# A change to a kernel

A Trainium2 kernel in Tile for eight cores. Each change is traced through the code before it is run; then its result is given, and at the end why.

## The inputs

From the reference program:

~~~python
D_MODEL = 1024
BATCH = 1
SEQ = 512
DEPTH = 2
GRID_W = 64
CTX_LEN = 256
HEAD_DIM = 64
MIX_WIDTH = D_MODEL
ATT_WIDTH = MIX_WIDTH // 2
RET_WIDTH = MIX_WIDTH // 4
FOURIER_WIDTH = MIX_WIDTH - ATT_WIDTH - RET_WIDTH
ATT_Q_HEADS = ATT_WIDTH // HEAD_DIM
ATT_KV_HEADS = ATT_Q_HEADS // 4
ATT_GROUP = ATT_Q_HEADS // ATT_KV_HEADS
KV_WIDTH = ATT_KV_HEADS * HEAD_DIM
WINDOW = 128
BLOCK = 128
RET_HEADS = RET_WIDTH // HEAD_DIM
RET_CHUNK = 128
FOURIER_GROUPS = 4
FOURIER_DIM = FOURIER_WIDTH // FOURIER_GROUPS
PROJ_SIZES = (ATT_WIDTH, KV_WIDTH, KV_WIDTH, RET_WIDTH, RET_WIDTH, RET_WIDTH, RET_WIDTH, RET_WIDTH, FOURIER_WIDTH)
PROJ_WIDTH = ATT_WIDTH + 2 * KV_WIDTH + 5 * RET_WIDTH + FOURIER_WIDTH
D_FF = 4 * D_MODEL
N_MOD = 6
ROPE_BASE = 10000.0
EPS = 1e-6
NEG_INF = -1e30
kernel_name = 'hybrid_parallel_heads_dit_block'
_drawn_inputs = setup_float32
def setup_float32(seed: int = 0) -> dict:
    key = jax.random.key(0)
    ks = jax.random.split(key, 20)
    f32 = jnp.float32
    def nrm(k, shape, scale):
        return jax.random.normal(k, shape, f32) * scale
    base_logit = jnp.asarray(np.log(2.0 ** (5 + np.arange(RET_HEADS)) - 1.0), f32)
    return {
        'x': nrm(ks[0], (BATCH, SEQ, D_MODEL), 1.0),
        'c': nrm(ks[1], (BATCH, D_MODEL), 1.0),
        'ctx': nrm(ks[2], (BATCH, CTX_LEN, D_MODEL), 1.0),
        'c_ctx': nrm(ks[3], (D_MODEL,), 1.0),
        'w_mod': nrm(ks[4], (DEPTH, D_MODEL, N_MOD * D_MODEL), 0.5 * D_MODEL ** -0.5),
        'b_mod': nrm(ks[5], (DEPTH, N_MOD * D_MODEL), 0.01),
        'norm1_g': 1.0 + nrm(ks[6], (DEPTH, D_MODEL), 0.01),
        'norm2_g': 1.0 + nrm(ks[7], (DEPTH, D_MODEL), 0.01),
        'w_in': nrm(ks[8], (DEPTH, D_MODEL, PROJ_WIDTH), D_MODEL ** -0.5),
        'w_out': nrm(ks[9], (DEPTH, MIX_WIDTH, D_MODEL), MIX_WIDTH ** -0.5),
        'q_norm_g': 1.0 + nrm(ks[10], (DEPTH, HEAD_DIM), 0.01),
        'k_norm_g': 1.0 + nrm(ks[11], (DEPTH, HEAD_DIM), 0.01),
        'attn_sink': nrm(ks[12], (DEPTH, ATT_Q_HEADS), 0.5),
        'ret_decay_logit': base_logit[None, None, :] + nrm(ks[13], (DEPTH, 2, RET_HEADS), 0.1),
        'ret_gn_g': 1.0 + nrm(ks[14], (DEPTH, RET_WIDTH), 0.01),
        'fourier_w': nrm(ks[15], (DEPTH, FOURIER_GROUPS, FOURIER_DIM, FOURIER_DIM), FOURIER_DIM ** -0.5),
        'w_ff1': nrm(ks[16], (DEPTH, D_MODEL, D_FF), D_MODEL ** -0.5),
        'w_ff2': nrm(ks[17], (DEPTH, D_FF, D_MODEL), D_FF ** -0.5),
    }
def setup_float32(seed=0):
    import zlib
    import numpy as np
    out = dict(_drawn_inputs(seed))
    spreads = {}
    factors = {'norm1_g': 8.0,
     'norm2_g': 8.0,
     'q_norm_g': 8.0,
     'k_norm_g': 8.0,
     'attn_sink': 8.0,
     'ret_gn_g': 8.0}
    for name, (base, spread) in spreads.items():
        noise = np.random.default_rng([zlib.crc32(name.encode()), seed]).standard_normal(out[name].shape)
        drawn = base * np.exp(spread * noise) if base else spread * noise
        out[name] = jnp.asarray(drawn.astype(out[name].dtype))
    for name, factor in factors.items():
        out[name] = (out[name] * factor).astype(out[name].dtype)
    return out
def setup_inputs():
    return {k: jnp.asarray(v).astype(jnp.bfloat16) for k, v in setup_float32(0).items()}
~~~

## The kernel

This version passes the check below. Parts that the changes do not touch are left out, as marked.

~~~python
import contextlib
import numpy as np
import ml_dtypes
import concourse.bass as bass
from concourse import mybir
ACT = mybir.ActivationFunctionType
OP = mybir.AluOpType
AX = mybir.AxisListType
BF = mybir.dt.bfloat16
F32 = mybir.dt.float32
ALL = ("core_a", "core_b", "hbm")
GROUPS = [list(range(8))]
# ... lines 13 to 61 left out
    big[1, 512:640] = 1.0
    def dft(n):
        a = 2 * np.pi * (np.outer(np.arange(n), np.arange(n)) % n) / n
        return np.cos(a) / np.sqrt(n), np.sin(a) / np.sqrt(n)
    lc, ls = dft(512)
    xc, xs = dft(256)
    dc, ds = dft(64)
    fl = np.stack([lc.reshape(4, 128, 512), ls.reshape(4, 128, 512)], 0).transpose(2, 0, 1, 3).reshape(128, -1)
    fx = np.stack([xc.reshape(2, 128, 256), xs.reshape(2, 128, 256)], 0).transpose(2, 0, 1, 3).reshape(128, -1)
    fd = np.concatenate([dc, -ds], 1)
    b = ml_dtypes.bfloat16
    return dict(
        rope=rope.astype(np.float32),
        dec=dec.astype(np.float32),
        big=big.astype(b),
        fl=fl.astype(b),
        fx=fx.astype(b),
        fd=fd.astype(b),
    )
# ... lines 81 to 99 stand in the diff
            for it in insts:
                tc.add_manual_dep(
                    dma.ins,
                    it.ins.name,
                    mybir.DependencyInfo(mybir.DependencyClass.Sync, mybir.DependencyReason.DATA),
                    reason="pace loads",
                )
    def bcast(ap, shape):
        return ap.to_broadcast(shape)
    with contextlib.ExitStack() as es:
        cp = es.enter_context(tc.sbuf_pool(name="consts", bufs=1))
        wp = es.enter_context(tc.sbuf_pool(name="weights", bufs=1))
        ap_ = es.enter_context(tc.sbuf_pool(name="acts", bufs=1))
        sp2 = es.enter_context(tc.sbuf_pool(name="small", bufs=2))
        up = es.enter_context(tc.sbuf_pool(name="uni", bufs=1))
        u2 = es.enter_context(tc.sbuf_pool(name="uni2", bufs=1))
        pm = es.enter_context(tc.psum_pool(name="pm", bufs=3))
        pv_ = es.enter_context(tc.psum_pool(name="pv", bufs=1))
        pb = es.enter_context(tc.psum_pool(name="pb", bufs=2))
        def mm_tile():
            return pm.tile([128, 512], F32, name="mm")
# ... lines 121 to 124 left out
        at = es.enter_context(tc.sbuf_pool(name="at", bufs=1))
# ... lines 126 to 128 left out
        S.dma_start(out=cvec[:, 0:1], in_=ins["c"].rearrange("b p -> p b"))
        S.dma_start(out=cvec[:, 1:2], in_=ins["c_ctx"].rearrange("(p b) -> p b", b=1))
# ... lines 131 to 134 left out
        ident = big[:, 0:128]
# ... lines 136 to 139 left out
        xloads = [SP.dma_start(out=xt[:, 2 * j : 2 * j + 2, :], in_=xl[:, 2 * j : 2 * j + 2, :]) for j in range(2)]
        vecs = cp.tile([128, 128], BF, name="vecs")
        S.dma_start(out=vecs[0:96, :], in_=ins["b_mod"].rearrange("l (a p) -> (l a) p", p=128))
        S.dma_start(out=vecs[96:112, :], in_=ins["norm1_g"].rearrange("l (a p) -> (l a) p", p=128))
        S.dma_start(out=vecs[112:128, :], in_=ins["norm2_g"].rearrange("l (a p) -> (l a) p", p=128))
        rope = cp.tile([128, 4, 4, 64], F32, name="rope")
        xloads.append(0)
        xloads[2] = SP.dma_start(out=rope[:].rearrange("p a b c -> p (a b c)"), in_=tabs["rope"][:, :])
# ... lines 148 to 179 left out
            t, o = (wmC, b) if l else ((wmA, b) if b < 16 else (wmB, b - 16))
            return t[:, 128 * o : 128 * o + 128]
        ones = cp.tile([128, 128], BF, name="ones")
        V.memset(ones[:], 1.0 / 1024)
        epst = cp.tile([128, 1], F32, name="epst")
        V.memset(epst[:], EPS)
        eps64 = cp.tile([128, 1], F32, name="eps64")
        V.memset(eps64[:], 64 * EPS)
        one1 = cp.tile([128, 1], F32, name="one1")
        V.memset(one1[:], 1.0)
        def exchange(*xs):
            with tc.collective(replica_groups=GROUPS, shared_outs=[x[0] for x in xs], sems=len(xs)) as cc:
                incs = []
                for sem, (dst, src, kw) in zip(cc.sems, xs):
                    incs.append(cc.remote_dma_broadcast_einops(dst, src, remote_sem=sem, **kw))
                for sem, inc, x in zip(cc.sems, incs, xs):
                    cc.wait_inc(sem, inc, acquire=[x[0]])
        AG = dict(repeat="R p f -> S p R f")
# ... lines 198 to 203 stand in the diff
                T.matmul(ps[:], lhsT=ident, rhs=rhs, start=True, stop=True)
        wsend = up.tile([128, 8, 512], BF, name="wsend0", offset=16384)
        win = wp.tile([128, 8, 512], BF, name="win")
        def spread_win(wloc, wsend, engs):
            def grp(ap, d):
                n = ap.shape[1] // 64
                return bcast(ap.rearrange("p (h e) -> p h e", e=64).unsqueeze(2), [128, n, d, 64])
            def out4(c, d):
                return wsend[:, :, c : c + 64].rearrange("p (h d) e -> p h d e", d=d)
            ops = [
                (out4(256, 4), grp(wloc[:, 512:640], 4)),
                (out4(384, 4), grp(wloc[:, 640:768], 4)),
                (wsend[:, :, 0:64], wloc[:, 0:512].rearrange("p (h e) -> p h e", e=64)),
                (out4(64, 2), grp(wloc[:, 768:1024], 2)),
                (out4(320, 2), grp(wloc[:, 1024:1280], 2)),
                (out4(448, 2), grp(wloc[:, 1280:1536], 2)),
                (out4(128, 2), wloc[:, 1536:2048].rearrange("p (d h e) -> p h d e", d=2, h=4)),
                (out4(192, 2), grp(wloc[:, 2048:2304], 2)),
            ]
            r = []
            for i, (o, a) in enumerate(ops):
                e = engs[i % len(engs)]
                r.append((e.copy if e is S else e.tensor_copy)(o, a))
            return r
        spread_win(wloc, wsend, [V])
        ce = cp.tile([128, 2], F32, name="ce")
        sc = cp.tile([128, 2], BF, name="sc")
        S.activation(ce[:], cvec[:], ACT.Exp, scale=-1.0)
        V.tensor_scalar(ce[:], ce[:], 1e30, 1.0, OP.min, OP.add)
        V.reciprocal(ce[:], ce[:])
        V.tensor_tensor(sc[:], ce[:], cvec[:], OP.mult)
        mod = cp.tile([128, 2, 48, 2], F32, name="mod")
        modp0 = cp.tile([128, 32], F32, name="modp0")
# ... lines 237 to 250 stand in the diff
        ssx = cp.tile([128, 6], F32, name="ssx")
        rix = cp.tile([128, 6], F32, name="rix")
        xsq = u2.tile([128, 1024], BF, name="xsq", offset=12288)
        vt_ps = mm_tile()
        vtp = vt_ps[:].bitcast(BF)[:, 0:128]
        T.transpose(vtp, vecs[:], ident)
        vt = cp.tile([128, 128], F32, name="vt")
        V.tensor_copy(vt[:], vtp)
        bmod = vt[:, 0:96].rearrange("p (l b) -> p l b", l=2)
        ng = [vt[:, 96:112].rearrange("p (l b) -> p l b", l=2), vt[:, 112:128].rearrange("p (l b) -> p l b", l=2)]
        def load_x(t0, gate=None):
            for t in (t0, t0 + 1):
                S.activation(xsq[:], xt[:, t, :], ACT.Square, accum_out=ssx[:, t : t + 1])
            S.activation(rix[:, t0 : t0 + 2], ssx[:, t0 : t0 + 2], ACT.Ln, scale=1.0 / 1024, bias=epst[:])
            S.activation(rix[:, t0 : t0 + 2], rix[:, t0 : t0 + 2], ACT.Exp, scale=-0.5)
            for t in (t0, t0 + 1):
# ... lines 267 to 278 stand in the diff
        gain = cp.tile([128, 2, 2, 2, 8], F32, name="gain")
        def make_gain(l, n):
            for s in range(2):
# ... lines 282 to 287 stand in the diff
        def fold_gain(l, engs, streams=(1, 0)):
            r = []
            for s in streams:
                for k in range(8):
                    r.append(engs[s].tensor_scalar(ws[s][:, k, :], win[:, k, :], gain[:, l, 0, s, k : k + 1], None, OP.mult))
            return r
        def fold_shift(l):
            V.tensor_copy(shb[:], mod[:, l, 0:8, :])
            ps = mm_tile()
# ... lines 297 to 303 stand in the diff
            for h in range(2):
                ps = mm_tile()
                pt = ps[:].bitcast(BF)
                for j in range(4):
                    T.transpose(pt[:, 96 * j : 96 * j + 96], xtok[:, 128 * (4 * h + j) : 128 * (4 * h + j) + 128], ident[0:96, 0:96])
                S.copy(xT[:, 4 * h : 4 * h + 4, :].rearrange("p a b -> p (a b)"), pt[:, 0:384])
        GC = cp.tile([128, 5, 2, 128], F32, name="GC")
        GS = cp.tile([128, 4, 2, 128], F32, name="GS")
        def rope_tables(l, eng, gate):
            r = []
            for i in range(2):
                r.append(eng.tensor_copy(GC[:, 4, i, 0:64], qkg8[:, l, i, :]))
                if l == 0:
                    r.append(eng.memset(GC[:, 4, i, 64:128], 1.0 if i == 0 else 0.125))
            for i in range(2):
                g = bcast(qkg8[:, l, i, :].unsqueeze(1), [128, 4, 64])
                r.append(eng.tensor_tensor(GC[:, 0:4, i, 0:64], rope[:, 0, :, :], g, OP.mult))
                r.append(eng.tensor_tensor(GS[:, :, i, 0:64], rope[:, 1, :, :], g, OP.mult))
            if l == 0:
                for i in range(2):
                    mul = 1.0 if i == 0 else 0.125
                    r.append(eng.tensor_scalar(GC[:, 0:4, i, 64:128], rope[:, 2, :, :], mul, None, OP.mult))
                    r.append(eng.tensor_scalar(GS[:, :, i, 64:128], rope[:, 3, :, :], mul, None, OP.mult))
            gate_on(r, gate)
        qkg8 = cp.tile([128, 2, 2, 64], F32, name="qkg8")
        gate_on(G.tensor_copy(qkg8[:, :, 0, :], qkg[:, :, 0, :]), m0r)
        gate_on(G.tensor_scalar(qkg8[:, :, 1, :], qkg[:, :, 1, :], 8.0, None, OP.mult), m0r)
        rope_tables(0, G, m0r)
        lg = cp.tile([128, 2], F32, name="lg")
        lt = cp.tile([128, 2], F32, name="lt")
        D = cp.tile([128, 2, 128], F32, name="D")
        xiT = cp.tile([128, 2, 128], BF, name="xiT")
        wco = cp.tile([128, 2, 6, 6], F32, name="wco")
        wcs = cp.tile([128, 2, 32], BF, name="wcs")
        def decay_consts():
            dl = sml[:, 2:4]
# ... lines 340 to 346 stand in the diff
                G.tensor_tensor(D[:, l, :], D[:, l, :], dec[:, 128:256], OP.mult)
                S.activation(xiT[:, l, :], dec[:, 256:384], ACT.Exp, scale=lg[:, l : l + 1])
                w_ = wco[:, l, :, :].rearrange("p s t -> p (s t)")
                S.activation(w_, dec[:, 384:420], ACT.Exp, scale=lg[:, l : l + 1])
                G.tensor_tensor(w_, w_, dec[:, 420:456], OP.mult)
        def fourier_consts():
            for l in range(2):
                ps = mm_tile()
                T.matmul(ps[:, 0:32], lhsT=fd[:], rhs=fw[:, l, :], start=True, stop=True)
                S.copy(wcs[:, l, :].rearrange("p (j q) -> p j q", j=2), ps[:, 0:32].rearrange("p (q j) -> p j q", j=2))
        sq_last = [None]
        def rms(lo, hi):
            w = hi - lo
            sq = ap_.tile([128, 8, w], BF, name=f"sq{w}")
            if w == 64:
                sq_last[0] = sq[:].rearrange("p b f -> p (b f)")
            S.activation(sq[:], xT[:, :, lo:hi], ACT.Square)
            ps = mm_tile()
            for k in range(8):
                T.matmul(ps[:, 0:w], lhsT=ones[:], rhs=sq[:, k, :], start=(k == 0), stop=(k == 7))
# ... lines 367 to 370 left out
        def norm2(l, s, eng):
# ... lines 372 to 374 left out
            eng.tensor_tensor(xg[:], xT[:, :, lo:hi], bcast(gain[:, l, 1, s, :].unsqueeze(2), [128, 8, w]), OP.mult)
# ... lines 376 to 379 left out
            for h in range(nh):
                a = ap_.tile([128, f, w], BF, name=f"a{s}{h}")
                x_ = xg[:, f * h : f * h + f, :]
                eng.tensor_tensor(x_, x_, bcast(ri[:].unsqueeze(1), [128, f, w]), OP.mult)
                eng.tensor_tensor(a[:], x_, bcast(mod[:, l, 24 + f * h : 24 + f * h + f, s].unsqueeze(2), [128, f, w]), OP.add)
                outs_.append(a)
            return outs_
        def resid(l, m, psv, lo, hi, s):
            tmp = u2.tile([128, 8, 96], F32, name="rtmp", offset=0)
            for f0, f1, apv in psv:
                V.tensor_tensor(tmp[:, f0:f1, lo:hi], apv, bcast(mod[:, l, 8 * m + f0 : 8 * m + f1, s].unsqueeze(2), [128, f1 - f0, hi - lo]), OP.mult)
                V.tensor_tensor(xT[:, f0:f1, lo:hi], xT[:, f0:f1, lo:hi], tmp[:, f0:f1, lo:hi], OP.add)
        wout = wp.tile([128, 10, 1024], BF, name="wout")
        wf1 = wp.tile([128, 8, 512], BF, name="wf1")
        wf2 = wp.tile([128, 4, 1024], BF, name="wf2")
        def load_wout(l):
            w = ins["w_out"][l]
            r = []
            for h in range(2):
                r.append(SP.dma_start(out=wout[0:64, 4 * h : 4 * h + 4, :], in_=w[256 * h : 256 * h + 256, :].rearrange("(R p) o -> p R o", p=64)))
            rv = w[512:768, :].rearrange("(h p) o -> p h o", p=64)
            dv = wout[64:128, 0:8, :].rearrange("p (h d) o -> p h d o", d=2)
            for d in range(2):
                r.append(SP.dma_start(out=dv[:, :, d, :], in_=rv))
            r.append(SP.dma_start(out=wout[:, 8:10, :], in_=w[768:1024, :].rearrange("(p j) o -> p j o", j=2)))
# ... lines 405 to 412 left out
        for l in range(2):
# ... lines 414 to 418 left out
            def inproj(t0, mid=None):
                s = 1 if t0 == 4 else 0
                c0 = 256 if (s == 1 and not need_ctx) else 0
                ps = big_tile()
                for k in range(8):
                    if mid is not None and k in mid:
                        mid[k]()
                    for i in range(2):
                        t = t0 + i
                        first = T.matmul(ps[:, 512 * i + c0 : 512 * i + 512], lhsT=aT[:, k, 128 * t : 128 * t + 128], rhs=ws[s][:, k, c0:512], start=(k == 0), stop=False)
                if l == 0 and t0 == 4:
                    fold_shift(0)
                for i in range(2):
                    last = T.matmul(ps[:, 512 * i + c0 : 512 * i + 512], lhsT=sel[s], rhs=biasr[:, c0:512], start=False, stop=True)
                return ps, last
            def post(t0, ps):
                s = 1 if t0 == 4 else 0
                if s == 1 and not need_ctx:
                    n, g0 = 2, 1
                    pv = ps[:].rearrange("p (i c) -> p i c", c=512)[:, :, 256:512]
                    em_o = etm[:, t0 : t0 + 2, 1, :]
                    qk_o = qkr[:, t0 : t0 + 2, 1, :]
                else:
                    n, g0 = 4, 0
                    pv = ps[:].rearrange("p (n c) -> p n c", c=256)
                    em_o = etm[:, t0 : t0 + 2, :, :].rearrange("p i g c -> p (i g) c")
                    qk_o = qkr[:, t0 : t0 + 2, :, :].rearrange("p i g c -> p (i g) c")
                sqk = sp2.tile([128, 4, 64], F32, name="sqk")
                S.activation(sqk[:, 0:n, :], pv[:, :, 0:64], ACT.Square)
                S.copy(em_o, pv[:, :, 128:256])
                rsq = sp2.tile([128, 4], F32, name="rsq")
                V.tensor_reduce(rsq[:, 0:n], sqk[:, 0:n, :], AX.X, OP.add)
# ... lines 451 to 453 left out
                if s == 0:
                    t3 = sp2.tile([128, 4, 128], F32, name="t3")
                    gc = GC[:, t0 : t0 + 2, :, :].rearrange("p i g c -> p (i g) c")
                    gs = GS[:, t0 : t0 + 2, :, :].rearrange("p i g c -> p (i g) c")
# ... lines 458 to 464 left out
                    for h in range(2):
                        G.tensor_tensor(bo[:, :, h, :], b2[:, :, h, :], b3[:, :, 1 - h, :], OP.add)
                    for h in range(2):
                        V.tensor_tensor(a2[:, :, :, h, :], a2[:, :, :, h, :], a3[:, :, :, 1 - h, :], OP.add)
                    V.tensor_tensor(qk_o[:, :, 0:64], t2[:, :, 0:64], bcast(rsq[:].unsqueeze(2), [128, 4, 64]), OP.mult)
                else:
# ... lines 471 to 473 left out
                    G.tensor_copy(qk_o[:, :, 64:128], tv[:, :, 64:128])
                    V.tensor_tensor(qk_o[:, :, 0:64], tv[:, :, 0:64], bcast(rsq[:, 0:n].unsqueeze(2), [128, n, 64]), OP.mult)
            def transp(t0):
                gl = (1,) if (t0 == 4 and not need_ctx) else (0, 1)
                ps = mm_tile()
                pt = ps[:].bitcast(BF)
                for g in gl:
                    for i in range(2):
                        T.transpose(pt[:, 256 * g + 128 * i : 256 * g + 128 * i + 128], qkr[:, t0 + i, g, :], ident)
                g0 = gl[0]
                def copy():
                    V.tensor_copy(qkT[:, g0:2, 128 * t0 : 128 * t0 + 256], pt[:, 256 * g0 : 512].rearrange("p (g c) -> p g c", c=256))
                return copy
# ... lines 487 to 490 left out
            rgt, ut, vtk, rvt = (etm[:, :, g, 64 * h : 64 * h + 64] for g in range(2) for h in range(2))
            rkt = qkr[:, :, 1, 64:128]
            m1 = ap_.tile([128, 8, 96], BF, name="m1")
            fo = ap_.tile([32, 8, 96], BF, name="fo")
            def to_m1(dst, lat_src, ctx_src, cps):
                cps[0](dst[:, :, 0:64], lat_src.rearrange("p (S f) -> p S f", S=8))
                if need_ctx:
                    cps[1](dst[:, :, 64:96], ctx_src.rearrange("p (S f) -> p S f", S=8))
            z = u2.tile([128, 768], BF, name="z", offset=0)
            fps = {}
            def fourier_lat(t0):
                if t0 == 0:
                    fps[0] = mm_tile()
                ps = fps[0]
                for t in (t0, t0 + 1):
                    for c in range(2):
                        T.matmul(ps[64 * c : 64 * c + 64, :], lhsT=ut[:, t, :], rhs=fl[:, c, t, :], start=(t == 0), stop=(t == 3))
            def fourier_z():
# ... lines 509 to 516 stand in the diff
                pl = mm_tile()
                T.matmul(pl[0:32, 0:512], lhsT=wcs[:, l, :], rhs=z[:, 0:512], start=True, stop=True)
                if need_ctx:
                    pc = mm_tile()
                    T.matmul(pc[0:32, 0:256], lhsT=wcs[:, l, :], rhs=z[:, 512:768], start=True, stop=True)
                def copies():
                    S.copy(fo[:, :, 0:64], pl[0:32, :].rearrange("p (S f) -> p S f", S=8))
                    if need_ctx:
                        S.copy(fo[:, :, 64:96], pc[0:32, 0:256].rearrange("p (S f) -> p S f", S=8))
                return copies
            vz = u2.tile([128, 28, 64], BF, name="vz", offset=1536)
            A = u2.tile([128, 6, 128], BF, name="A", offset=5120)
            rqx = u2.tile([128, 6, 128], BF, name="rqx", offset=6656)
            stb = u2.tile([128, 6, 64], BF, name="stb", offset=8192)
            gg = u2.tile([128, 6, 64], F32, name="gg", offset=8960)
            ge = u2.tile([128, 6, 64], F32, name="ge", offset=10496)
            osq = u2.tile([128, 6, 64], F32, name="osq", offset=12032)
            yb = u2.tile([128, 6, 64], BF, name="yb", offset=13568)
            rvc = u2.tile([128, 6, 64], BF, name="rvc", offset=14336)
            rvm = sp2.tile([128, 6], F32, name="rvm")
            tx = NT
            def ret_center(s0, ns):
                V.tensor_reduce(rvm[:, s0 : s0 + ns], rvt[:, s0 : s0 + ns, :], AX.X, OP.add)
                V.scalar_tensor_tensor(rvc[:, s0 : s0 + ns, :], bcast(rvm[:, s0 : s0 + ns].unsqueeze(2), [128, ns, 64]), -1.0 / 64, rvt[:, s0 : s0 + ns, :], OP.mult, OP.add)
            def ret_vz(eng, s0, ns):
                nt = tx if s0 == 4 else 4
                o = 0 if s0 == 4 else 12 + 4 * s0
                eng.tensor_tensor(
                    vz[:, o : o + ns * nt, :].rearrange("p (s t) e -> p s t e", s=ns),
                    bcast(rvc[:, s0 : s0 + ns, :].unsqueeze(2), [128, ns, nt, 64]),
                    bcast(wco[:, l, s0 : s0 + ns, 0:nt].unsqueeze(3), [128, ns, nt, 64]),
                    OP.mult,
                )
            def ret_states():
                ps = mm_tile()
                for i, s_ in enumerate((4, 5)):
                    T.matmul(ps[64:128, 0 : 64 * tx], lhsT=rkt[:, s_, :], rhs=vz[:, tx * i : tx * i + tx, :].rearrange("p t e -> p (t e)"), start=(i == 0), stop=(i == 1))
                for s_ in range(4):
                    T.matmul(ps[64:128, 0:256], lhsT=rkt[:, s_, :], rhs=vz[:, 12 + 4 * s_ : 16 + 4 * s_, :].rearrange("p t e -> p (t e)"), start=False, stop=(s_ == 3), skip_group_check=True)
                S.copy(stb[64:128, 0:tx, :].rearrange("p t e -> p (t e)"), ps[64:128, 0 : 64 * tx])
            def ret_scores(t0, t1, later=False):
                ps = mm_tile()
                for t in range(t0, t1):
                    T.matmul(ps[:, 128 * (t - t0) : 128 * (t - t0) + 128], lhsT=qkT[64:128, 1, 128 * t : 128 * t + 128], rhs=qkT[64:128, 0, 128 * t : 128 * t + 128], start=True, stop=True)
                n = t1 - t0
                def decay():
                    V.tensor_tensor(A[:, t0:t1, :], ps[:, 0 : 128 * n].rearrange("p (t i) -> p t i", t=n), bcast(D[:, l, :].unsqueeze(1), [128, n, 128]), OP.mult)
                if not later:
                    decay()
                G.tensor_tensor(
                    rqx[64:128, t0:t1, :],
                    qkT[64:128, 0, 128 * t0 : 128 * t1].rearrange("p (t i) -> p t i", t=n),
                    bcast(xiT[64:128, l, :].unsqueeze(1), [64, n, 128]),
                    OP.mult,
                )
                return decay
            def ret_gate1():
                S.activation(ge[:, 0:NT, :], rgt[:, 0:NT, :], ACT.Exp, scale=-1.0)
                V.tensor_scalar(ge[:, 0:NT, :], ge[:, 0:NT, :], 1e30, 1.0, OP.min, OP.add)
            def ret_gate2():
# ... lines 577 to 579 left out
                G.tensor_tensor(gg[:, 0:NT, :], gsrc, bcast(gng[:, l, :].unsqueeze(1), [128, NT, 64]), OP.mult)
                G.tensor_tensor(gg[:, 0:NT, :], gg[:, 0:NT, :], ge[:, 0:NT, :], OP.mult)
            ro = {}
            def ret_out():
                po = big_tile()
                for t in range(NT):
                    o = po[:, 64 * t : 64 * t + 64]
                    T.matmul(o, lhsT=A[:, t, :], rhs=rvc[:, t, :], start=True, stop=False)
                    T.matmul(o, lhsT=rqx[64:128, t, :], rhs=stb[64:128, t, :], start=False, stop=True)
# ... lines 589 to 592 left out
            def ret_red():
                s2 = ro["s"]
                V.tensor_reduce(s2[:, 0:NT], osq[:, 0:NT, :], AX.X, OP.add)
# ... lines 596 to 600 left out
            def ret_fin():
                pyt = mm_tile()
                pyb = pyt[:].bitcast(BF)
                for t in range(NT):
                    T.transpose(pyb[64:128, 128 * t : 128 * t + 128], yb[:, t, :], ident)
                return lambda: to_m1(m1[64:128], pyb[64:128, 0:512], pyb[64:128, 512:768], [V.tensor_copy, S.copy])
            pav, att = {}, {}
            def att_s(n):
                lat = n < 4
                blocks = [b for b in (n - 1, n, n + 1) if 0 <= b < 4] if lat else []
                if lat:
                    ps, e0 = big_tile(), 512
                    msk = []
                    c0 = 512 - 128 * len(blocks)
                    if n > 0:
                        msk.append((c0, big[:, 128:256]))
                    if n < 3:
                        msk.append((384, big[:, 256:384]))
                    T.matmul(ps[:, c0:512], lhsT=qT(n), rhs=kT(blocks[0], blocks[-1] + 1), start=True, stop=False)
                    for i, (c, mk) in enumerate(msk):
                        T.matmul(ps[:, c : c + 128], lhsT=ident, rhs=mk, start=False, stop=(i == len(msk) - 1))
                else:
                    ps, e0, c0 = mm_tile(), 0, 0
                T.matmul(ps[:, e0 : e0 + 256], lhsT=qT(n), rhs=kT(4, 6), start=True, stop=True)
                T.matmul(ps[:, e0 + 256 : e0 + 257], lhsT=ident, rhs=sml[:, l : l + 1], start=True, stop=True)
                st = dict(ps=ps, c0=c0, wdt=e0 + 257 - c0, kb=blocks + [4, 5])
                att[n] = st
            def att_max(n):
                st = att[n]
                st["nm"] = sp2.tile([128, 1], F32, name="nm")
                V.tensor_reduce(st["nm"][:], st["ps"][:, st["c0"] : st["c0"] + st["wdt"]], AX.X, OP.max, negate=True)
            def att_exp(n):
                st = att[n]
# ... lines 634 to 636 left out
            def att_nrm(n):
                st = att[n]
# ... lines 639 to 641 left out
            def att_x(n):
                st = att[n]
                pst = mm_tile()
                st["pt"] = pst[:].bitcast(BF)
                for i in range(len(st["kb"])):
                    T.transpose(st["pt"][:, 128 * i : 128 * i + 128], st["P"][:, 128 * i : 128 * i + 128], ident)
            def att_c(n, eng):
                st = att[n]
                st["PT"] = sp2.tile([128, 640], BF, name="PT")
                w = 128 * len(st["kb"])
                (eng.copy if eng is S else eng.tensor_copy)(st["PT"][:, 0:w], st["pt"][:, 0:w])
            def att_o(n):
                st = att[n]
                key, off = ("l", 128 * n) if n < 4 else ("c", 128 * (n - 4))
                if key not in pav:
                    pav[key] = pv_.tile([128, 512], F32, name="pav")
                o, kb = pav[key], st["kb"]
                for i, b in enumerate(kb):
                    T.matmul(o[0:64, off : off + 128], lhsT=vtk[:, b, :], rhs=st["PT"][:, 128 * i : 128 * i + 128], start=(i == 0), stop=(i == len(kb) - 1))
            def att_m1(key):
                o = pav[key]
                if key == "c":
                    return S.copy(m1[0:64, :, 64:96], o[0:64, 0:256].rearrange("p (S f) -> p S f", S=8))
                return S.copy(m1[0:64, :, 0:64], o[0:64, :].rearrange("p (S f) -> p S f", S=8))
            def att_soft(n):
                att_max(n)
                att_exp(n)
                att_nrm(n)
            em = ap_.tile([128, 8, 96], BF, name="em")
            ef = ap_.tile([128, 2, 96], BF, name="ef")
            ex_f = (ef[:], fo[:].rearrange("p s f -> p (s f)"), dict(rearrange="R (j q) (S f) -> S (R q) j f", sizes={"q": 16, "S": 8}))
            if l == 0:
                ps0, ip4 = inproj(4)
                load_x(0, fg[-1])
                fourier_consts()
                post(4, ps0)
                load_x(2, fg[-1])
                ps1, _ = inproj(0)
# ... lines 680 to 686 stand in the diff
                def mid():
                    for fn in (att_s, att_max, att_exp, att_nrm):
                        for n in (4, 5):
                            fn(n)
                ps2, inproj_done = inproj(2, {2: mid})
                ret_center(0, 2)
                wloc1 = at.tile([128, 2304], BF, name="wloc1", offset=8192)
                wsend1 = at.tile([128, 8, 512], BF, name="wsend1", offset=0)
                gate_on(load_wout(0), ip4)
# ... lines 696 to 723 stand in the diff
                c0_ = transp(0)
                post(2, ps1)
                c0_()
                ps2, _ = inproj(4)
# ... lines 728 to 777 stand in the diff
            att_c(2, S)
            att_o(2)
            att_x(3)
            ret_y()
            att_c(3, V)
            fin = ret_fin()
            att_o(3)
            done = att_m1("l")
# ... lines 786 to 792 stand in the diff
                exchange(ex_f, (modr1[:], modp1[:], AG), (em[:], m1[:], A2A), (win[:], wsend1[:], A2A))
                mflat = mod[:].rearrange("p l b s -> p (l b s)")[:, 32:192]
                gate_on(V.tensor_reduce(mflat, modr1[:].rearrange("p R f -> p f R"), AX.X, OP.add), done)
                V.tensor_tensor(mod[:, 0, 16:48, :], mod[:, 0, 16:48, :], bcast(bmod[:, 0, 16:48].unsqueeze(2), [128, 32, 2]), OP.add)
                V.tensor_tensor(mod[:, 1, :, :], mod[:, 1, :, :], bcast(bmod[:, 1, :].unsqueeze(2), [128, 48, 2]), OP.add)
                make_gain(0, 1)
                make_gain(1, 0)
                make_gain(1, 1)
            else:
                exchange(ex_f, (em[:], m1[:], A2A))
            w = 96 if need_ctx else 64
            for h in range(2):
                px = mm_tile()
                for ob in range(4):
                    o = px[:, 96 * ob : 96 * ob + w]
                    for k in range(10):
                        rhs = em[:, k, 0:w] if k < 8 else ef[:, k - 8, 0:w]
                        mmw = T.matmul(o, lhsT=wout[:, k, 128 * (4 * h + ob) : 128 * (4 * h + ob) + 128], rhs=rhs, start=(k == 0), stop=(k == 9))
# ... lines 811 to 824 left out
            warm(13, sq_last[0])
# ... lines 826 to 831 left out
            for kh in range(2):
                for kf_ in range(4):
                    o = pf[kf_ // 2][:, 512 * (kf_ % 2) : 512 * (kf_ % 2) + 512]
                    for k in range(4 * kh, 4 * kh + 4):
                        ff1_mm = T.matmul(o, lhsT=wf1[:, k, 128 * kf_ : 128 * kf_ + 128], rhs=eal[kh][:, :, k % 4, :], start=(k == 0), stop=(k == 7))
                    if kh == 1:
                        relu2(o, kf_, 0, 512)
            if l == 0:
                gate_on(load_wout(1), ff1_mm)
                gate_on(fold_gain(1, [V, V], (0, 1)), ff1_mm)
                rope_tables(1, G, ff1_mm)
            def ff2(ob, y, c0, N):
                ps = mm_tile()
                for k in range(4):
                    T.matmul(ps[:, 0:N], lhsT=wf2[:, k, 128 * ob : 128 * ob + 128], rhs=ht[:, k, c0 : c0 + N], start=(k == 0), stop=(k == 3))
                (S.copy if ob % 2 else V.tensor_copy)(y, ps[:, 0:N].rearrange("p (S f) -> p S f", S=8))
            def ysum(ey, nb, wd, lo, hi, s, f0, l=l):
                ps = mm_tile()
                N = nb * wd
                for r in range(8):
                    T.matmul(ps[:, 0:N], lhsT=ident, rhs=ey[:, r, :, :].rearrange("p b f -> p (b f)"), start=(r == 0), stop=(r == 7))
                resid(l, 5, [(f0, f0 + nb, ps[:, 0:N].rearrange("p (b t) -> p b t", b=nb))], lo, hi, s)
            parts = [(0, 4), (4, 8)] if l == 0 else [(0, 4), (4, 6), (6, 8)]
            yl = [up.tile([128, 8, b - a, 64], BF, name=f"yl{a}_{b}", offset=12288 + 1024 * a) for a, b in parts]
            eyl = [up.tile([128, 8, b - a, 64], BF, name=f"eyl{a}_{b}", offset=1024 * a) for a, b in parts]
# ... lines 857 to 860 left out
            if l == 0:
# ... lines 862 to 882 left out
                for kf_ in range(4):
                    ps = mm_tile()
                    for k in range(8):
                        T.matmul(ps[:, 0:256], lhsT=wf1[:, k, 128 * kf_ : 128 * kf_ + 128], rhs=eac[:, :, k, :], start=(k == 0), stop=(k == 7))
# ... lines 887 to 898 left out
                warm(13, xbs[0][:].rearrange("p b f -> p (b f)"))
# ... lines 900 to 906 left out
        for (a, b), ey in zip(parts, eyl):
# ... lines 908 to 911 left out
            ps = mm_tile()
            pt = ps[:].bitcast(BF)
            for i in range(n):
                T.transpose(pt[0:64, 128 * i : 128 * i + 128], xo[:, i, :], ident)
# ... lines 916 to 923 left out
~~~

## The check

Each version is built for the chip and then run in the instruction-level simulator with its race detector on. The run must end, and the outputs must be finite and agree with the reference within bounds. A version can fail by a data race, a semaphore race, a deadlock, NaN or inf, wrong values, a read of memory that it has not written, or a refusal by the build. The simulator fills memory that was never written with NaN and refuses most reads of bytes that still belong to an earlier tile. Tile gives a tile its slot at its first write; tiles of one tag take their slots in the order in which the code first writes them, while other ready work may be reordered; a deadlock over slots is found when the kernel is built. The race detector takes semaphore waits and drains, with what follows from them, as order. Queue order serves between TensorE's matmuls and transposes, except in the row-tile case below; on another engine it does not order a compute instruction's write after an earlier compute instruction's read, whatever the distance. It also counts as data races, when nothing orders them, two engines on one PSUM bank and 32-partition quadrant, reads included; two matmuls from different row tiles of one tiling mode into one bank and quadrant; and two Pool instructions in which different Q7 cores both read or both write the same 16 partitions, the cores being counted from each operand's start partition. A wait on an engine's compute instruction covers its earlier compute instructions. Most reads of SBUF or PSUM bytes last written under another tensor's name are refused, padding included.

## Change 1, to the kernel above

~~~diff
--- before.py
+++ after.py
@@ -81,19 +81,19 @@
 def kernel(tc, ins, outs):
     nc = tc.nc
     SP = nc.sync
-    pinned = [False]
+    pinned = set()
     class Ordered:
-        def __init__(self, eng):
-            self.eng = eng
+        def __init__(self, eng, key):
+            self.eng, self.key = eng, key
         def __getattr__(self, name):
             fn = getattr(self.eng, name)
             def call(*a, **k):
                 r = fn(*a, **k)
-                if pinned[0]:
+                if self.key in pinned:
                     tc.keep_in_program_order(r)
                 return r
             return call
-    V, S, T, G = Ordered(nc.vector), Ordered(nc.scalar), Ordered(nc.tensor), Ordered(nc.gpsimd)
+    V, S, T, G = (Ordered(e, k) for e, k in ((nc.vector, "V"), (nc.scalar, "S"), (nc.tensor, "T"), (nc.gpsimd, "G")))
     tabs = {k: nc.inline_tensor(v, name="tab_" + k) for k, v in _tables().items()}
     def gate_on(dmas, *insts):
         for dma in dmas if isinstance(dmas, (list, tuple)) else [dmas]:
@@ -198,6 +198,11 @@
         A2A = dict(rearrange="R p S f -> S p R f")
         def flat(t):
             return t[:].rearrange("p R b f -> p R (b f)")
+        def fill(n, rhs):
+            ps = pv_.tile([128, 512], F32, name="pav")
+            for _ in range(n):
+                for c in (0, 64):
+                    T.matmul(ps[c : c + 64, :], lhsT=ident[:, c : c + 64], rhs=rhs, start=True, stop=True)
         def warm(n, rhs):
             ps = pv_.tile([128, 512], F32, name="pav")
             for _ in range(n):
@@ -237,14 +242,12 @@
         modr0 = cp.tile([128, 8, 32], F32, name="modr0")
         modp1 = cp.tile([128, 160], F32, name="modp1")
         modr1 = cp.tile([128, 8, 160], F32, name="modr1")
-        def mods(blocks, sb, between=None):
-            ps = mm_tile()
+        def mods(blocks, ps):
             for i, (l, b) in enumerate(blocks):
-                if between is not None and i == len(blocks) // 2:
-                    between()
                 T.matmul(ps[:, 2 * i : 2 * i + 2], lhsT=wmblk(l, b), rhs=sc[:], start=True, stop=True)
-            return (V.tensor_copy if sb is modp0 else S.copy)(sb[:], ps[:, 0 : 2 * len(blocks)])
-        gate_on(xloads, mods([(0, b) for b in range(16)], modp0))
+        mods0_ps = mm_tile()
+        mods([(0, b) for b in range(16)], mods0_ps)
+        gate_on(xloads, V.tensor_copy(modp0[:], mods0_ps[:, 0:32]))
         exchange((win[:], wsend[:], A2A), (modr0[:], modp0[:], AG))
         warm(9, wmA[:, 0:512])
         aT = at.tile([128, 8, 768], BF, name="aT", offset=0)
@@ -267,12 +270,18 @@
                 sx = V.tensor_scalar(xt[:, t, :], xt[:, t, :], rix[:, t : t + 1], None, OP.mult)
                 if gate is not None:
                     gate_on(sx, gate)
+            def copy(t):
                 ps = mm_tile()
                 pt = ps[:].bitcast(BF)
                 for k in range(8):
                     T.transpose(pt[:, 128 * k : 128 * k + 128], xt[:, t, 128 * k : 128 * k + 128], ident)
                 V.tensor_copy(aT[:, :, 128 * t : 128 * t + 128], pt.rearrange("p (k f) -> p k f", k=8))
-        load_x(4)
+            if gate is None:
+                return copy
+            copy(t0)
+            copy(t0 + 1)
+        pinned.add("V")
+        copy4 = load_x(4)
         m0 = mod[:, 0, 0:16, :].rearrange("p b s -> p (b s)")
         m0r = V.tensor_reduce(m0, modr0[:].rearrange("p R f -> p f R"), AX.X, OP.add)
         V.tensor_tensor(mod[:, 0, 0:16, :], mod[:, 0, 0:16, :], bcast(bmod[:, 0, 0:16].unsqueeze(2), [128, 16, 2]), OP.add)
@@ -282,6 +291,7 @@
                 sca = mod[:, l, 24 * n + 8 : 24 * n + 16, s]
                 V.scalar_tensor_tensor(gain[:, l, n, s, :], sca, 1.0, ng[n][:, l, :], OP.add, OP.mult)
         make_gain(0, 0)
+        copy4(4)
         ws = [wp.tile([128, 8, 512], BF, name=f"ws{s}") for s in range(2)]
         shb = cp.tile([128, 8, 2], BF, name="shb")
         biasr = cp.tile([2, 512], BF, name="biasr")
@@ -297,7 +307,9 @@
             for k in range(8):
                 T.matmul(ps[0:2, :], lhsT=shb[:, k, :], rhs=win[:, k, :], start=(k == 0), stop=(k == 7))
             S.copy(biasr[:], ps[0:2, :])
+        copy4(5)
         fg = fold_gain(0, [V, V])
+        pinned.clear()
         gate_on(late + load_wmod_rest(), fg[0])
         xT = cp.tile([128, 8, 96], F32, name="xT")
         def own_x():
@@ -340,7 +352,7 @@
             gate_on(S.activation(lt[:], dl, ACT.Abs), m0r)
             S.activation(lt[:], lt[:], ACT.Exp, scale=-1.0)
             S.activation(lt[:], lt[:], ACT.Ln, bias=one1[:])
-            gate_on(V.tensor_scalar(lg[:], dl, 0.0, None, OP.min), m0r)
+            gate_on(V.tensor_scalar(lg[:], dl, 0.0, None, OP.min), fg[-1])
             V.tensor_tensor(lg[:], lg[:], lt[:], OP.subtract)
             for l in range(2):
                 S.activation(D[:, l, :], dec[:, 0:128], ACT.Exp, scale=lg[:, l : l + 1])
@@ -509,8 +521,8 @@
                 S.copy(z[:, 0:512], fps[0][:])
             def fourier_ctx():
                 ps = mm_tile()
-                for c in range(2):
-                    for t in range(2):
+                for t in range(2):
+                    for c in range(2):
                         T.matmul(ps[64 * c : 64 * c + 64, 0:256], lhsT=ut[:, 4 + t, :], rhs=fx[:, c, t, :], start=(t == 0), stop=(t == 1))
                 S.copy(z[:, 512:768], ps[:, 0:256])
             def fourier2():
@@ -680,7 +692,7 @@
                 ret_center(4, 2)
                 decay_consts()
                 ret_vz(G, 4, 2)
-                pinned[0] = True
+                pinned.update("VSTG")
                 c4_ = transp(4)
                 c4_()
                 post(0, ps1)
@@ -696,28 +708,32 @@
                 gate_on(SP.dma_start(out=wloc1[:], in_=ins["w_in"][1, :, :]), inproj_done)
                 gate_on(load_wf1(0), inproj_done)
                 gate_on(load_wf2(0), inproj_done)
-                transp(0)()
+                c0_ = transp(0)
                 att_x(4)
                 att_x(5)
+                c0_()
                 post(2, ps2)
+                fourier_lat(0)
+                fourier_lat(2)
+                att_s(0)
+                d45 = ret_scores(4, 6, True)
+                fourier_ctx()
                 att_c(4, S)
                 att_c(5, S)
-                att_s(0)
-                d45 = ret_scores(4, 6, True)
-                def between():
-                    att_o(4)
-                    att_o(5)
-                    att_m1("c")
-                mods([(0, b) for b in range(16, 48)] + [(1, b) for b in range(48)], modp1, between)
-                ret_center(2, 2)
+                fourier_z()
+                att_o(4)
+                att_o(5)
+                att_m1("c")
+                mblk = [(0, b) for b in range(16, 48)] + [(1, b) for b in range(48)]
+                mods(mblk[0:24], att[0]["ps"][:, 800:848])
                 d45()
-                ret_vz(G, 0, 4)
-                warm(2, wout[:, 9, 0:512])
                 transp(2)()
                 att_max(0)
+                ret_center(2, 2)
+                ret_vz(G, 0, 4)
             else:
                 ps0, _ = inproj(0, {2: ctx_sum, 6: ctx_norm})
-                pinned[0] = True
+                pinned.update("VSTG")
                 post(0, ps0)
                 natural(1)
                 ps1, inproj_done = inproj(2)
@@ -728,50 +744,54 @@
                 c2_ = transp(2)
                 post(4, ps2)
                 c2_()
+                fourier_lat(0)
                 gate_on([load_wf1(1), load_wf2(1)], inproj_done)
                 G.memset(m1[:, :, 64:96], 0.0)
                 G.memset(fo[:, :, 64:96], 0.0)
-                warm(2, wout[:, 9, 0:512])
-                transp(4)()
+                c4_ = transp(4)
+                fourier_lat(2)
+                ret_center(0, 4)
+                c4_()
                 att_s(0)
-                ret_center(0, 4)
+                fourier_z()
                 ret_center(4, 2)
                 ret_vz(G, 0, 4)
                 ret_vz(G, 4, 2)
                 att_max(0)
             att_exp(0)
+            if l == 0:
+                S.copy(modp1[:, 0:48], att[0]["ps"][:, 800:848])
             att_s(1)
             d04 = ret_scores(0, 4, True)
+            fcopy = fourier2()
             att_max(1)
-            fourier_lat(0)
-            ret_states()
+            ret_gate1()
             att_exp(1)
+            if l == 0:
+                mods(mblk[24:80], att[1]["ps"][:, 800:912])
+                S.copy(modp1[:, 48:160], att[1]["ps"][:, 800:912])
+            fill(2, wout[:, 9, 0:512])
+            d04()
             att_nrm(0)
-            d04()
             att_s(2)
-            fourier_lat(2)
-            fourier_z()
             att_x(0)
+            fcopy()
             att_c(0, S)
             att_nrm(1)
             att_s(3)
             att_x(1)
+            ret_states()
             att_max(2)
             att_exp(2)
             att_max(3)
             att_exp(3)
-            ret_gate1()
             att_c(1, V)
-            if l == 0:
-                fourier_ctx()
-            fcopy = fourier2()
             ret_gate2()
             ret_out()
             att_o(0)
             att_o(1)
             att_nrm(2)
             ret_sq()
-            fcopy()
             att_x(2)
             att_nrm(3)
             ret_red()
@@ -786,7 +806,7 @@
             fin()
             if l == 0:
                 own_x()
-            pinned[0] = False
+            pinned.clear()
             warm(4, wout[:, 9, 0:512])
             if l == 0:
                 gate_on(spread_win(wloc1, wsend1, [V]), done)
~~~

### Trace

1. The diff, hunk by hunk.
 - `pinned` becomes a set of engine keys; each `Ordered` engine pins only if its own key is present.
 - `fill` is new: a `pv_` tile "pav", matmuls into two 64-partition halves.
 - `mods` takes a PSUM region from its caller; the first call uses `mods0_ps = mm_tile()` columns 0:32 and `modp0`.
 - `load_x` gets an inner `copy(t)`; with no gate it returns that function. `pinned.add("V")`, `copy4(4)`, `copy4(5)` and `pinned.clear()` surround gains and folds.
 - `lg` is gated on `fg[-1]` instead of `m0r`.
 - `fourier_ctx` swaps its two loops.
 - Layer 0 pins all four engines, defers the `transp(0)` copy, and moves `fourier_lat`, `ret_scores(4, 6)`, `fourier_ctx`, `att_c`, `fourier_z`; `mods` writes `att[0]["ps"][:, 800:848]`.
 - Layer 1 moves `fourier_lat`, `fourier_z`, `transp(4)`, `ret_center`.
 - The shared part moves `ret_states`, `ret_gate1`, `fourier2`, `d04`, and adds the second `mods` part, two copies to `modp1` and `fill(2)`.

2. The pin set. `pinned.update("VSTG")` adds four single characters, which are the four keys given to `V, S, T, G`. After it, every instruction through these wrappers is held in program order on its engine until `pinned.clear()`. `att_c(4, S)` tests `eng is S`, true for the wrapper, so its copy is pinned too.

3. `mods0_ps` and early V pinning. Columns 0:32 hold 16 blocks of two, matching `modp0` of 32. Could V pinning stall `copy4`? V runs the two `tensor_scalar` operations on `xt`, then `m0r`, the bias add, the gains, copy 4, copy 5 and the folds. The transposes need only `xt` and slots of "mm". The earlier holders, `mods0_ps` and `vt_ps`, are freed by V copies written earlier. Both token tiles 4 and 5 are copied before the fold. That closes.

4. `lg` gated on `fg[-1]`. `decay_consts` is called after `fold_gain` was written, and the folds are V instructions that do not read `lg`. No cycle forms.

5. The loop swap in `fourier_ctx`. For t = 0, c = 0 and c = 1 write partitions 0:64 and 64:128; for t = 1 they accumulate. The Trainium skill's PSUM page says that `first_mm` clears the bits of the bank only in the quadrants written. The halves are quadrants 0-1 and 2-3, so interleaving the two groups keeps both sums. Same with `fourier_lat`, which already interleaves this way.

6. `modp1` regions. `mblk` has 32 + 48 = 80 blocks. The first 24 give columns 800:848 (48 wide), the other 56 give 800:912 (112 wide), and 48 + 112 = 160, the width of `modp1`. Does the write disturb the scores? `att_s(0)` uses columns up to 768 inclusive. The new columns share the bank starting at column 512; their `start=True` clears bits but not data, and the score groups there are complete single matmuls. `att_max` reads up to column 768. Engine conflicts on that bank are ordered by the dependency tracking by bank. For n = 1 the `mods` matmuls come after `att_exp(1)` and wait for it. This place closes.

7. The pool "mm" in the layer 0 segment. `pm` has `bufs=3` and `mm_tile` always names the tile "mm", so there are three slots. Before this segment, `mid` used two of these for `att_s(4)` and `att_s(5)`, whose reads are in `att_max` and `att_exp` within `mid` as far as printed. Running the new order by hand:
 - `c0_ = transp(0)`: tile a, first slot, written by T.
 - `att_x(4)`: tile b, second slot, kept until `att_c(4, S)`.
 - `att_x(5)`: tile c, third slot, kept until `att_c(5, S)`.
 - `c0_()`: V copies tile a out, so its slot is freed.
 - `post(2, ps2)`: on the printed lines, no "mm" tile.
 - `fourier_lat(0)`: `fps[0] = mm_tile()` is tile d and takes the freed slot; `fourier_lat(2)` uses the same tile. It is read only in `fourier_z`, by `S.copy(z[:, 0:512], fps[0][:])`.
 - `att_s(0)`: n < 4, a big tile, not "mm".
 - `d45 = ret_scores(4, 6, True)`: `ps = mm_tile()` is tile e, written at once by two matmuls.
 All three slots are occupied when tile e is to be written: b, c and d.

8. Who frees a slot for tile e? Tile b needs `att_c(4, S)`, tile c needs `att_c(5, S)`, tile d needs the copy in `fourier_z`. All three are on S, and all are written later. Could S reach one while T waits? The S order after `post(2, ps2)` is: `fourier_ctx`'s `S.copy(z[:, 512:768], ps[:, 0:256])`, then `att_c(4, S)`, `att_c(5, S)`, then the copy in `fourier_z`. S is pinned, so the `fourier_ctx` copy comes first.

9. What does that first S copy need? It reads tile f, written by four `fourier_ctx` matmuls. These follow the `ret_scores` matmuls on pinned T. Tile f is moreover a later "mm" tile, which must be first written after tile e. So the chain is: tile e waits for b, c or d to be released; each release waits for the `fourier_ctx` copy on S; that copy waits for tile f; tile f waits for tile e. The cycle is closed.

10. Is there an escape? Deferring the pool order does not help, as both T and S are pinned and the tag order agrees. The `later=True` argument only delays the decay read of tile e on V. The removed code had `att_c(4, S)` and `att_c(5, S)` before `ret_scores(4, 6, True)`, with no `fourier_ctx` copy in front of them and no long-lived `fps[0]` at that point; two slots were thus released before tile e. In the new order that release comes too late. No schedule permitted by the pins breaks the cycle.

11. The other moves, briefly. In layer 1, `c4_` and `fps[0]` use two slots and `c4_()` frees one before `fourier_z`; no such cycle appears on the printed lines. `fill` writes both halves of one "pav" tile with `start=True` from one full row tile of 128 contraction rows, so no row-tile conflict arises; its slot follows the earlier "pav" tile, read by `att_m1("c")`. `ret_gate1` reads `rgt` of `etm`, filled in `post`. The left-out lines of `att_exp` and `att_nrm` cannot release tiles b, c or d, since those are read only where printed.

12. Weighing. The slot cycle in layer 0 is certain on every schedule and is found while the kernel is built, before any value is computed. Everything else traced closes. The forecast is that scheduling stops at the `ret_scores(4, 6, True)` tile in a deadlock over the three "mm" slots.

Verdict before the run: it deadlocks (chance of passing: 4 in 100).

### Result

The version deadlocked.

~~~text
concourse.bass_interp.DeadlockException: Deadlock detected!
Tile mm_600 (needed by I-601, InstMatmult from kernel.py::91) is waiting for a slot of tag 'mm' (without tag= or offset=, a tile's tag is its name) of pool 'pm' (bufs=3); all of that tag's slots are held by mm_563, mm_566, mm_586.
If the tiles on a line above must be live at the same time, raise bufs= for their tag or give some of them another tag.
Core 0, ins I-602, InstMatmult from kernel.py::91 deadlocked waiting for instruction I-601, InstMatmult from kernel.py::91 to start in instruction I-602
Core 0, ins I-605, InstMatmult from kernel.py::91 deadlocked waiting for instruction I-602, InstMatmult from kernel.py::91 to start in instruction I-605
~~~

## Trying a fix

Steps 7 to 9 found it. The message's mm_600, first needed by I-601, is tile e of `ret_scores(4, 6, True)`. Its holders mm_563, mm_566 and mm_586 are b, c and d. A repair must free b and c before `fourier_ctx` enters S's pinned order.

~~~diff
--- before.py
+++ after.py
@@ -717,8 +717,8 @@
                 fourier_lat(2)
                 att_s(0)
+                att_c(4, S)
+                att_c(5, S)
                 d45 = ret_scores(4, 6, True)
                 fourier_ctx()
-                att_c(4, S)
-                att_c(5, S)
                 fourier_z()
                 att_o(4)
~~~

Both `att_c` copies need only transposes already issued, so b and c go free. Tile e takes one slot and the `fourier_ctx` tile the other, while `fps[0]` keeps the third until `fourier_z`. Later, the `d04` tile, `pl` and `pc` fill all three slots, but `d04()` frees one before `att_x(0)`, and `fcopy()` does not need that transpose. The main risk is an unseen order or overlap in left-out lines that the build stop concealed. Chance of passing: 80 in 100.

The patched version passed the check.

The pass confirms the slot cycle and shows no second fault for the check; the patched version was not run on a chip. The patch cures the fault and keeps the change. It gives up having `fourier_ctx`'s copy ahead of the two `att_c` copies on S, and its matmuls now wait for a released slot. The forecast's `pc` in layer 0 rests on `need_ctx`, whose definition is left out. No hunk was tested alone. The sentence that a repair must free b and c is too strict. Released slots could also come from b and d, with `att_c(4, S)` and `fourier_z()` written before `ret_scores(4, 6, True)`; that order was not run.

## Why change 1 failed

The rule comes from the code and the check's slot rules: `pm` has `bufs=3`, tiles of one tag are first written in code order, and `pinned.update("VSTG")` also holds T and S to it. A new tile therefore needs a release that does not itself wait for that tile, neither through a T instruction pinned behind its first write nor through a later tile of the tag. Before the change, both `att_c` copies were written before the score tile, and `fps[0]` did not yet hold a slot.

On a chip. The build stops while the instructions are being ordered, so no program exists and nothing reaches a chip.

The trace in hindsight. The forecast was right, and by the real cause. Steps 7 to 9 decided it and hold; the patched version, which changes only the place of the two `att_c` calls, passes.

Step 11's clause that the slot of `fill` follows the "pav" tile read by `att_m1("c")` holds in layer 0 only: `fill` also runs in layer 1, whose branch calls no `att_m1("c")`.

Steps 7 and 11 rested partly on left-out lines of `post`, `att_exp` and `att_nrm`. The pass bears out the bank sharing of the `mods` columns and the loop swap for the check only.

To carry over. When a change reorders calls whose engines are pinned to program order, list the tiles of each tag that are live at each new first write, and check that some holder's release does not wait for that tile. The wait may run through its own engine's earlier instructions, through a pinned instruction behind the tile's first write, or through a later tile of the same tag.
